# A change to a kernel

A Trainium2 kernel in raw Bass. Each change is traced through the code before it is run; then its result is given, and at the end why.

## The inputs

From the reference program:

~~~python
D_MODEL = 1024
BATCH = 1
SEQ = 512
DEPTH = 1
HEAD_DIM = 64
D_ATTN = D_MODEL // 2
N_ATTN_HEADS = D_ATTN // HEAD_DIM
D_RNN = D_MODEL - D_ATTN
LRU_BLOCK = 64
N_LRU_BLOCKS = D_RNN // LRU_BLOCK
D_MIX = D_ATTN + D_RNN
D_IN_PROJ = 3 * D_ATTN + 2 * D_RNN
DILATED_PATTERNS = ((128, 1), (512, 4), (2048, 16))
ATTN_BLOCK = 128
CONV_WIDTH = 4
LRU_C = 8.0
D_FF = 2816
FFN_RES_WEIGHT = 0.5
N_SUBLAYERS = 3
RMS_EPS = 1e-6
kernel_name = "hybrid_dilated_attn_rglru_macaron_block"
_drawn_inputs = setup_inputs
def setup_inputs(seed: int = 0) -> dict:
    key = jax.random.key(seed)
    ks = jax.random.split(key, 20)
    f32 = jnp.float32
    nrm = lambda k, shape, fan_in: jax.random.normal(k, shape, f32) * (fan_in ** -0.5)
    u = jax.random.uniform(ks[17], (DEPTH, D_RNN), f32, minval=0.9, maxval=0.999)
    return {
        "x": jax.random.normal(ks[0], (BATCH, SEQ, D_MODEL), f32),
        "c": jax.random.normal(ks[1], (BATCH, D_MODEL), f32),
        "w_ada": 0.5 * nrm(ks[2], (DEPTH, D_MODEL, N_SUBLAYERS * 3 * D_MODEL), D_MODEL),
        "b_ada": 0.01 * jax.random.normal(ks[3], (DEPTH, N_SUBLAYERS * 3 * D_MODEL), f32),
        "norm_gain": 1.0 + 0.05 * jax.random.normal(ks[4], (DEPTH, 2 * N_SUBLAYERS, D_MODEL), f32),
        "ffn1_w_in": nrm(ks[5], (DEPTH, D_MODEL, 2 * D_FF), D_MODEL),
        "ffn1_w_out": nrm(ks[6], (DEPTH, D_FF, D_MODEL), D_FF),
        "mix_w_in": nrm(ks[7], (DEPTH, D_MODEL, D_IN_PROJ), D_MODEL),
        "conv_w": nrm(ks[8], (DEPTH, CONV_WIDTH, D_RNN), CONV_WIDTH),
        "conv_b": 0.01 * jax.random.normal(ks[9], (DEPTH, D_RNN), f32),
        "lru_w_x": nrm(ks[10], (DEPTH, N_LRU_BLOCKS, LRU_BLOCK, LRU_BLOCK), LRU_BLOCK),
        "lru_b_x": 0.01 * jax.random.normal(ks[11], (DEPTH, D_RNN), f32),
        "lru_w_a": nrm(ks[12], (DEPTH, N_LRU_BLOCKS, LRU_BLOCK, LRU_BLOCK), LRU_BLOCK),
        "lru_b_a": 0.01 * jax.random.normal(ks[13], (DEPTH, D_RNN), f32),
        "lru_lambda": jnp.log(u) - jnp.log1p(-u),
        "mix_w_out": nrm(ks[14], (DEPTH, D_MIX, D_MODEL), D_MIX),
        "ffn2_w_in": nrm(ks[15], (DEPTH, D_MODEL, 2 * D_FF), D_MODEL),
        "ffn2_w_out": nrm(ks[16], (DEPTH, D_FF, D_MODEL), D_FF),
    }
def setup_inputs(seed=0):
    import zlib
    import numpy as np
    out = dict(_drawn_inputs(seed))
    spreads = {}
    factors = {'conv_b': 3.66, 'lru_b_x': 23.944, 'lru_b_a': 40.567}
    for name, (base, spread) in spreads.items():
        noise = np.random.default_rng([zlib.crc32(name.encode()), seed]).standard_normal(out[name].shape)
        drawn = base * np.exp(spread * noise) if base else spread * noise
        out[name] = __import__('jax').numpy.asarray(drawn.astype(out[name].dtype))
    for name, factor in factors.items():
        out[name] = (out[name] * factor).astype(out[name].dtype)
    return out
~~~

## The kernel

This version passes the check below. Parts that the changes do not touch are left out, as marked.

~~~python
from contextlib import ExitStack
import numpy as np
import concourse.bass as bass
from concourse import mybir
D, S, FF, P = 1024, 512, 2816, 128
KD, KF = D // P, FF // P
DA = DR = D // 2
HD, HEADS = 64, 8
NT = S // P
CT = DR // P
TAPS = 4
EPS = 1e-6
F32, F32R, I32 = mybir.dt.float32, mybir.dt.float32r, mybir.dt.int32
ALU, ACT = mybir.AluOpType, mybir.ActivationFunctionType
SLOTS = 4
PHASES = [("ffn_in", KF, KD // 2), ("ffn_out", KD // 2, KF // 2), ("mix_in", 10, KD // 2),
          ("mix_out", KD // 2, KD // 2), ("ffn_in", KF, KD // 2), ("ffn_out", KD // 2, KF // 2)]
START = [0]
for _, g_, c_ in PHASES:
    START.append(START[-1] + g_ * c_)
USES = [[0] * SLOTS]
for _, g_, c_ in PHASES:
    USES.append([USES[-1][s] + g_ * len(range(s, c_, SLOTS)) for s in range(SLOTS)])
MIX_ORDER = [0, 2, 4, 6, 1, 3, 5, 8, 7, 9]
AT = {g: i for i, g in enumerate(MIX_ORDER)}
OUT_FIRST = [(0, 2), (0, 0), (1, 2), (1, 0), (0, 1), (1, 1), (0, 3), (1, 3)]
OUT_ORDER = [2, 0, 1, 3]
ADA_PE = 1
Y_AT = [94, 96, 104]
T_LAG, PV_LAG = 2, 4
Y_STEPS = [0, 24, 48]
TURNS = [("x", 0), ("x", 1), ("y", 0), ("x", 2), ("y", 1), ("x", 3), ("y", 2), ("y", 3)]
ADA_COLS = 9 * D // 512
NU = HEADS * NT
def back(ph, j):
    return (3, 3, 3, 7)[j] if j < 4 else 4
def locate(n):
    ph = max(i for i in range(6) if START[i] <= n)
    j = n - START[ph]
    g, c = divmod(j, PHASES[ph][2])
    slot = c % SLOTS
    behind_long = PHASES[ph][2] != 4 and g or PHASES[ph][2] == 4 and g == 0 and ph and PHASES[ph - 1][2] != 4
    b = back(ph, c) if behind_long else 4
    if ph in (0, 2, 4) and j < 8:
        g, c = j % 2, j // 2
    elif ph == 3:
        g, c = OUT_FIRST[j] if j < 8 else (g, OUT_ORDER[c])
    return ph, g, c, slot, b
def mixer_events():
    ev = {}
    def at(h, *e):
        ev.setdefault(h, []).append(e)
# ... lines 53 to 82 left out
EVENTS = mixer_events()
def build(nc, x, c, w_ada, b_ada, norm_gain, ffn1_w_in, ffn1_w_out, mix_w_in, conv_w, conv_b,
          lru_w_x, lru_b_x, lru_w_a, lru_b_a, lru_lambda, mix_w_out, ffn2_w_in, ffn2_w_out, out):
    ctx = ExitStack()
    with ctx:
        def sem(name):
            return ctx.enter_context(nc.semaphore(name))
        place = [-(-nc.sbuf_base // 32) * 32]
        def sb(name, shape, dt=F32, at=None):
            size = int(np.prod(shape[1:])) * 4
            off = place[0] if at is None else at
            if at is None:
                place[0] += -(-size // 32) * 32
            return nc.alloc_sbuf_tensor_at(name, shape, dt, offset=off)
# ... lines 97 to 124 left out
        ident = sb("ident", [P, P])
        mask = sb("mask", [P, S])
        wx = sb("wx", [P, CT, P])
        wa = sb("wa", [P, CT, P])
# ... lines 129 to 132 left out
        A = sb("A", [P, 3, KD])
        G = sb("G", [P, 3, KD])
# ... lines 135 to 139 left out
        rden = sb("rden", [P, 4, 1])
        assert place[0] <= nc.sbuf_usable_end, (place[0], nc.sbuf_usable_end)
        x_in = sb("x_in", [P, NT, D], at=y_at)
        att = sb("att", [P, 4, S], at=y_at)
# ... lines 144 to 157 left out
        ada0 = sb("ada0", [P, 4, KD, 512], at=arena)
        iot = sb("iot", [P, 3, S], I32, at=arena + 65536)
        cnt = sb("cnt", [P, 3, S], at=arena + 71680)
        rows_a = sb("rows_a", [120, P], at=arena + 77824)
        rows_b = sb("rows_b", [32, P], at=arena + 78336)
        rows_c = sb("rows_c", [KD, P], at=arena + 78848)
        assert arena + 73856 + 7 * 2048 <= arena_end
        xc = [lru[:, 0, :], lru[:, 1, :]]
        tx = [lru[:, 2, :], lru[:, 3, :]]
        aa = [lru[:, 4, :], lru[:, 5, :]]
        om = [lru[:, 6, :], hid_f[:, :]]
        ps = [ctx.enter_context(nc.psum_tensor(f"ps{i}", [P, 512], F32)) for i in range(8)]
# ... lines 170 to 173 left out
        x_loaded = [sem(f"x_loaded{t}") for t in range(NT)]
        ada0_in = [[sem(f"ada0_in{q}_{j}") for j in range(4)] for q in range(4)]
        ada0_done = sem("ada0_done")
        mod0_sum = sem("mod0_sum")
        mod0_ready = sem("mod0_ready")
        c_tr = sem("c_tr")
        c_ready = sem("c_ready")
        diag_ready = sem("diag_ready")
        wbd_in = sem("wbd_in")
        wbd_zero = sem("wbd_zero")
        out_done = sem("out_done")
        raw_in = [sem(f"raw_in{s}") for s in range(SLOTS)]
        ada_in = [sem(f"ada_in{s}") for s in range(SLOTS)]
        pool_consts = sem("pool_consts")
        pool_iota = sem("pool_iota")
        hi_done = sem("hi_done")
        lo_done = sem("lo_done")
        chunk_used = sem("chunk_used")
        cols_tr = sem("cols_tr")
        cols_ready = sem("cols_ready")
        tanh_c = sem("tanh_c")
        lam_abs = sem("lam_abs")
        silu_c_ready = sem("silu_c_ready")
        ada_done = sem("ada_done")
        ada_col = sem("ada_col")
        x_summed = sem("x_summed")
        x_tr = sem("x_tr")
        x0_ready = sem("x0_ready")
        xt_ready = sem("xt_ready")
        ss_ready = sem("ss_ready")
        rms_ready = sem("rms_ready")
# ... lines 205 to 255 left out
        def chunk_source(ph, g, c):
            if ph in w_in:
                v = w_in[ph].rearrange("(k p) (u f) -> p k u f", p=P, u=2)
                return [v[:, 2 * c + kk, :, bass.ds(g * P, P)] for kk in range(2)]
            if ph == 2:
                v = mix_w_in.rearrange("(k p) f -> p k f", p=P)
                return [v[:, 2 * c:2 * c + 2, MIX_ORDER[g] * 256:MIX_ORDER[g] * 256 + 256]]
            v = w_out[ph].rearrange("(k p) f -> p k f", p=P)
            return [v[:, 2 * c:2 * c + 2, bass.ds(g * 256, 256)]]
        def filled(ph, g, c):
            s = c % SLOTS
            per_group = len(range(s, PHASES[ph][2], SLOTS))
            before = sum(2 * (USES[q + 1][s] - USES[q][s]) if q in w_in else USES[q + 1][s] - USES[q][s]
                         for q in range(ph))
            each = 2 if ph in w_in else 1
            return 16 * (before + each * (c // SLOTS + 1)) + 16 * each * per_group * g
        def number(ph, g, c):
            return START[ph] + PHASES[ph][2] * g + c
        block = ctx.enter_context(nc.Block())
        @block.sync
        def _(sp_):
            def load(ph, g, c, s, n, b):
                if not isinstance(n, int) or n - b >= 0:
                    sp_.wait_ge(lo_done, n - b + 1)
                for kk, src in enumerate(chunk_source(ph, g, c)):
                    if ph in w_in:
                        dst = raw[:, s, kk * 256:kk * 256 + 256].rearrange("p (u f) -> p u f", u=2)
                    else:
                        dst = raw[:, s, :].rearrange("p (k f) -> p k f", k=2)
                    sp_.dma_start(dst, src).then_inc(raw_in[s], 16)
            def load_n(n):
                ph, g, c, s, b = locate(n)
                load(ph, g, c, s, n, b)
            def load_group(ph, g):
                for c in range(4):
                    load(ph, g, c, c, number(ph, g, c), 4)
            ada_v = w_ada.rearrange("(k p) n -> p k n", p=P)
            def load_ada(col, k, a):
                if not isinstance(a, int) or a >= SLOTS:
                    sp_.wait_ge(ada_done, a - (SLOTS - 1))
                sp_.dma_start(ada_raw[:, k % SLOTS, :], ada_v[:, k, bass.ds(col * 512, 512)])\
                    .then_inc(ada_in[k % SLOTS], 16)
# ... lines 298 to 353 left out
                sp_.dma_start(out[t * P:(t + 1) * P, :], x_out[:, t, :]).then_inc(out_done, 16)
            sp_.wait_ge(out_done, 16 * NT)
        @block.gpsimd
        def _(pool):
            nc.gpsimd.memset(ident[:], 0.0).then_inc(pool_consts, 1)
            pool.wait_ge(pool_consts, 1)
            nc.gpsimd.affine_select(out=ident[:], in_=ident[:], compare_op=ALU.not_equal, fill=1.0,
                                    base=0, pattern=[[-1, P]], channel_multiplier=1)\
                .then_inc(pool_consts, 1)
            nc.gpsimd.memset(ones[:], 1.0).then_inc(pool_consts, 1)
            nc.gpsimd.memset(eps[:], EPS).then_inc(pool_consts, 1)
            nc.gpsimd.iota(iot[:, 0, :], [[-1, S]], base=S - P, channel_multiplier=1)\
                .then_inc(pool_iota, 1)
            nc.gpsimd.memset(wx[:], 0.0)
            nc.gpsimd.memset(wa[:], 0.0).then_inc(wbd_zero, 1)
            def cut_lo_n(n):
                slot = locate(n)[3]
                pool.wait_ge(hi_done, n + 1)
                nc.gpsimd.tensor_tensor(w_lo[:, slot, :], raw[:, slot, :], w_hi[:, slot, :].bitcast(F32),
                                        ALU.subtract).then_inc(lo_done, 1)
            def add_x(s, k):
                pool.wait_ge(t_ready, 8 * s + k + 1)
                nc.gpsimd.tensor_tensor(xT[:, k, :], xT[:, k, :], y[:, k, :], ALU.add).then_inc(xt_ready, 1)
            for n in range(8):
                cut_lo_n(n)
            for s in range(2):
                n0 = START[2 * s + 2]
                if s == 0:
                    pool.wait_ge(lo_done, n0 + 2)
                else:
                    for n in range(START[2] + 8, n0 + 2):
                        cut_lo_n(n)
                cut_lo_n(n0 + 2)
                cut_lo_n(n0 + 3)
                for k in range(KD):
                    add_x(s, k)
                    if k >= 4:
                        cut_lo_n(n0 + k)
        @block.tensor
        def _(pe):
            def products(slot, kk, bank0, moving, start, stop):
                hi, lo = moving
                for b in range(2):
                    o = ps[bank0 + b][:, :]
                    col = kk * 256 + b * P
                    wh, wl = w_hi[:, slot, col:col + P], w_lo[:, slot, col:col + P]
                    nc.tensor.matmul(o, wh, hi, start=start, stop=False)
                    nc.tensor.matmul(o, wh, lo, start=False, stop=False)
                    last = nc.tensor.matmul(o, wl, hi, start=False, stop=stop)
                return last
            def last_chunk(n, slot, k0, hi, lo):
                pe.wait_ge(lo_done, n + 1)
                for b in range(2):
                    o = ps[2 + b][:, :]
                    for kk in range(2):
                        col = kk * 256 + b * P
                        wh, wl = w_hi[:, slot, col:col + P], w_lo[:, slot, col:col + P]
                        nc.tensor.matmul(o, wh, hi[:, k0 + kk, :], start=False, stop=False)
                        nc.tensor.matmul(o, wh, lo[:, k0 + kk, :], start=False, stop=False)
                        last = nc.tensor.matmul(o, wl, hi[:, k0 + kk, :], start=False, stop=kk == 1)
                    last.then_inc(tile_done if b == 0 else chunk_used, 1)
            def keep_warm(n):
                for _ in range(n):
                    nc.tensor.matmul(bank_mod[:, 384:512], ones[:, :], ident[:, :], start=True, stop=True)
            def over_h(n, slot, c, parity, h_tiles=None):
                pe.wait_ge(lo_done, n + 1)
                for kk in range(2):
                    k = 2 * c + kk
                    if h_tiles is not None:
                        pe.wait_ge(h_ready, h_tiles + k + 1)
                    last = products(slot, kk, 2 * parity, (h_hi[:, k, :], h_lo[:, k, :]), k == 0,
                                    k == KD - 1)
                last.then_inc(chunk_used, 1)
            def sum_mod(col, pieces):
                pe.wait_ge(ada_done, pieces)
                for j in range(4):
                    dst = bank_mod[:, bass.ds(4 * col + j, 1)]
                    last = nc.tensor.matmul(dst, ada_acc[:, 0, j * P:(j + 1) * P], ones[:, 0:1],
                                            start=True, stop=True)
                last.then_inc(ada_col, 1)
            def sum_tiles(s):
                parts = [yacc, gyacc[:, 0, :], gyacc[:, 1, :]] if s < 2 else [yacc]
                pe.wait_ge(y_step, Y_STEPS[s] + (24 if s < 2 else 6))
                for t in range(NT):
                    for q, part in enumerate(parts):
                        nc.tensor.matmul(bank_stat[:, 3 * t + q:3 * t + q + 1], part[:, t * P:(t + 1) * P],
                                         ones[:, 0:1], start=(t == 0 and q == 0), stop=False,
                                         skip_group_check=True)
# ... lines 442 to 470 left out
            def spread(j):
                pe.wait_ge(diag_ready, j + 1)
                bank = bank_tr if j in (2, 4) else bank_r
                nc.tensor.matmul(bank[:, :], ones[:, :], (diag_y if j % 2 else diag_x)[:, :, :],
                                 start=True, stop=True)\
                    .then_inc(rstd_ready, 1)
# ... lines 477 to 499 left out
                def group(g, parity):
                    pe.wait_ge(hid_f_done, g + (KF * f - 1))
                    for c in range(4):
                        over_h(4 * g + (n0 + c), c, c, parity)
# ... lines 504 to 584 left out
            def vtr(t):
                pe.wait_ge(mix_evac, AT[4 + t // 2] + 1)
                if t == 2:
                    pe.wait_ge(lru_a_done, 2)
                elif t:
                    pe.wait_ge(v_ready, t)
                for j in range(NT):
                    last = nc.tensor.transpose(bank_g[:, j * P:(j + 1) * P], vT[:, t % 2, j * P:(j + 1) * P],
                                               ident[:, :])
                last.then_inc(v_tr, 1)
# ... lines 595 to 630 left out
            def gate(t, w, n):
                pe.wait_ge(conv_done, t + 1)
                if n % 4 == 0:
                    pe.wait_ge(wbd_in, 64)
                    pe.wait_ge(v_ready, n // 2 + 2)
                elif n % 2:
                    pe.wait_ge(tx_done, n // 2 + 1)
                else:
                    pe.wait_ge(lru_a_done, n // 2)
                nc.tensor.matmul(bank_g[:, :], w[:, t, :], xc[t % 2], start=True, stop=True)\
                    .then_inc(gate_done, 1)
            for hp in range(112):
                n = START[2] + hp // 2
                ph, g, c, slot, _ = locate(n)
# ... lines 645 to 696 left out
        def _(act):
            def cut(s, n, b, loaded):
                act.wait_ge(raw_in[s], loaded)
                if not isinstance(n, int) or n - b >= 0:
                    act.wait_ge(chunk_used, n - b + 1)
                nc.scalar.activation(w_hi[:, s, :], raw[:, s, :], ACT.Copy).then_inc(hi_done, 1)
            def cut_hi_n(n):
                ph, _, _, s, b = locate(n)
                g, j = divmod(n - START[ph], PHASES[ph][2])
                cut(s, n, b, filled(ph, g, j))
            def cut_hi_group(ph, g, chunks=range(4)):
                for c in chunks:
                    cut(c, number(ph, g, c), 4, filled(ph, g, c))
            def root(j, src, wait_sem, value):
                act.wait_ge(wait_sem, value)
                nc.scalar.activation(rms[:, j % 2, :], src, ACT.Sqrt, bias=eps[:, 0:1],
                                     scale=1.0 / D).then_inc(rms_ready, 1)
            y_ss = bank_stat[:, 0:3 * NT].rearrange("p (t q) -> p t q", q=3)[:, :, 0]
            def turn(i):
                what, r = TURNS[i]
                act.wait_ge(out_tr, i + 1)
                dst = x_out if what == "x" else y_out
                for u in range(2):
                    nc.scalar.activation(dst[:, 2 * u:2 * u + 2, 256 * r:256 * r + 256],
                                         ps[6 + u][:, :].rearrange("p (t f) -> p t f", t=2), ACT.Copy)\
                        .then_inc(turned, 1)
            def cut_h(s, k):
                act.wait_ge(h_scaled, 8 * s + k + 1)
                m = 24 * s + k
                nc.scalar.activation(h_hi[:, k, :], tmp[:, k % 3, :], ACT.Identity,
                                     bias=mod[:, m:m + 1]).then_inc(h_hi_done, 1)
            def cut_all_h(s, n0):
                for k in range(KD):
                    if k >= 4:
                        cut_hi_n(n0 + k)
                    cut_h(s, k)
            def swiglu(f, g, parity, first):
                ahead = 7 if isinstance(g, int) and g == 0 else 4
                act.wait_ge(chunk_used, 4 * g + (START[4 * f] + ahead))
                if not first:
                    act.wait_ge(hid_f_done, KF * f + g)
                nc.scalar.activation(tmp[:, 0, :], ps[2 * parity][:, :], ACT.Tanh, scale=0.5)\
                    .then_inc(tanh_done, 1)
                act.wait_ge(hid_f_done, KF * f + g + 1)
                dst = hid_hi[:, g, :] if isinstance(g, int) else hid_hi[:, bass.ds(g, 1), :]
                src = hid_f[:, :] if isinstance(g, int) else hid_f[:, :].rearrange("p (o s) -> p o s", o=1)
                nc.scalar.activation(dst, src, ACT.Copy).then_inc(hid_hi_done, 1)
# ... lines 744 to 751 left out
                def square(m):
                    if m >= 2:
                        act.wait_ge(y_step, Y_STEPS[s] + (4 * (m - 2) + 2 if s < 2 else m - 1))
                    nc.scalar.activation(sq[:, m % 2, :], ps[2 * (g % 2) + m % 2][:, :], ACT.Square)\
                        .then_inc(ysq_done, 1)
                def scale(m):
                    nc.scalar.activation(y[:, m, :], ps[2 * (g % 2) + m % 2][:, :], ACT.Identity,
                                         scale=G[:, s, m:m + 1]).then_inc(y_done, 1)
# ... lines 760 to 770 left out
            def load_root_table():
                nc.scalar.activation(warm[:, :], eps[:, :], ACT.Sqrt)
# ... lines 773 to 849 left out
            def vtr(t):
                act.wait_ge(v_tr, t + 1)
                nc.scalar.activation(v_nat[:, :, t * P:(t + 1) * P],
                                     bank_g[:, :].rearrange("p (j f) -> p j f", j=NT), ACT.Copy)\
                    .then_inc(v_ready, 1)
# ... lines 855 to 872 left out
            def gate_x(t):
                act.wait_ge(gate_done, 2 * t + 1)
                if t >= 2:
                    act.wait_ge(scan_done, t - 1)
                nc.scalar.activation(tx[t % 2], bank_g[:, :], ACT.Tanh, bias=half_b[:, 0, t:t + 1],
                                     scale=0.5).then_inc(tx_done, 1)
# ... lines 879 to 891 left out
            def roots(pair):
                act.wait_ge(om_done, 2 * pair + 2)
                for b in range(2):
                    nc.scalar.activation(om[b], om[b], ACT.Sqrt).then_inc(sqrt_done, 1)
            def gelu(t):
                act.wait_ge(mix_evac, AT[8 + t // 2] + 1)
                if t:
                    act.wait_ge(gel_done, t)
                nc.scalar.activation(tmp[:, 2, :], gel[:, t, :], ACT.Square).then_inc(gsq_done, 1)
            def gelu_t(t):
                act.wait_ge(gu_done, t + 1)
                nc.scalar.activation(tmp[:, 2, :], tmp[:, 2, :], ACT.Tanh,
                                     scale=float(np.sqrt(2 / np.pi))).then_inc(gt_done, 1)
            def rec(t):
                act.wait_ge(rec_f_done, t + 1)
                nc.scalar.activation(mix_hi[:, 4 + t, :], gel[:, t, :], ACT.Copy).then_inc(rec_hi_done, 1)
            def run_events(hp):
                for e, arg in EVENTS.get(hp, ()):
                    if e == "evac":
                        evac(arg)
# ... lines 912 to 925 left out
                    elif e == "rec":
                        rec(arg)
            for hp in range(112):
                n = START[2] + hp // 2
                if hp >= 10 and hp % 2 == 0 and n < START[4] - 1:
                    cut_hi_n(n + 3)
                if hp == 90:
                    load_root_table()
                if hp in Y_AT:
                    take_y(1, 3, Y_AT.index(hp))
                run_events(hp)
            take_y(1, 3, 3)
            cut_hi_n(START[4] + 2)
# ... lines 939 to 945 left out
        def _(dve):
            steps = [0]
            def link(ins):
                steps[0] += 1
                ins.then_inc(dve_step, 1)
                dve.wait_ge(dve_step, steps[0])
            def cut(s, n):
                dve.wait_ge(hi_done, n + 1)
                nc.vector.tensor_tensor(w_lo[:, s, :], raw[:, s, :], w_hi[:, s, :].bitcast(F32),
                                        ALU.subtract).then_inc(lo_done, 1)
            def cut_lo_n(n):
                cut(locate(n)[3], n)
            def cut_lo_group(ph, g, chunks=range(4)):
                for c in chunks:
                    cut(c, number(ph, g, c))
            def ada(col, k, a):
# ... lines 962 to 964 left out
                if k == 0:
                    if not isinstance(col, int) or col > 4:
                        dve.wait_ge(ada_col, col - 4)
                    nc.vector.tensor_scalar(acc, ada_raw[:, s, :], silu_c[:, 2, 0:1], None, ALU.mult)\
                        .then_inc(ada_done, 1)
                else:
                    dve.wait_ge(ada_done, a)
                    nc.vector.scalar_tensor_tensor(acc, ada_raw[:, s, :], silu_c[:, 2, k:k + 1], acc,
                                                   ALU.mult, ALU.add).then_inc(ada_done, 1)
            def finish_mod(lo, hi, count):
                dve.wait_ge(ada_col, count)
                link(nc.vector.tensor_tensor(mod[:, lo:hi], bank_mod[:, lo:hi], cols_a[:, lo:hi], ALU.add))
            def make_a(s):
                return nc.vector.scalar_tensor_tensor(A[:, s, :], mod[:, 24 * s + 8:24 * s + 16], 1.0,
                                                      cols_a[:, 72 + 16 * s:80 + 16 * s], ALU.add, ALU.mult)
            def make_g(s):
                link(nc.vector.scalar_tensor_tensor(G[:, s, :], mod[:, 24 * s + 16:24 * s + 24], 1.0,
                                                    cols_a[:, 80 + 16 * s:88 + 16 * s], ALU.add, ALU.mult))
                if s != 1:
                    link(nc.vector.tensor_scalar(G[:, s, :], G[:, s, :], 0.5, None, ALU.mult))
                nc.vector.tensor_tensor(gg[:, s, :, 1], G[:, s, :], G[:, s, :], ALU.mult)\
                    .then_inc(g_ready, 1)
            def invert_rms(j):
                dve.wait_ge(rms_ready, j + 1)
                link(nc.vector.reciprocal(rms[:, j % 2, :], rms[:, j % 2, :]))
            def make_diag(j):
                diag = diag_y if j % 2 else diag_x
                for t in range(NT):
                    last = nc.vector.tensor_scalar(diag[:, t, :], ident[:, :], rms[:, j % 2, t:t + 1], None,
                                                   ALU.mult)
                last.then_inc(diag_ready, 1)
            def scale_h(s, k):
                if k >= 3:
                    dve.wait_ge(h_ready, 8 * s + k - 2)
                bank = bank_tr if s else bank_r
                nc.vector.scalar_tensor_tensor(tmp[:, k % 3, :], xT[:, k, :], A[:, s, k:k + 1],
                                               bank[:, :], ALU.mult, ALU.mult).then_inc(h_scaled, 1)
            def rest_h(s, k):
                dve.wait_ge(h_hi_done, 8 * s + k + 1)
                m = 24 * s + k
                nc.vector.scalar_tensor_tensor(h_lo[:, k, :], tmp[:, k % 3, :], mod[:, m:m + 1],
                                               h_hi[:, k, :].bitcast(F32), ALU.add,
                                               ALU.subtract).then_inc(h_ready, 1)
            def next_h(s, n0):
# ... lines 1009 to 1012 left out
                link(nc.vector.tensor_tensor(new, stat[:, :, 1], r, ALU.mult))
                link(nc.vector.scalar_tensor_tensor(new, stat[:, :, 2], 2.0, new, ALU.mult, ALU.add))
                link(nc.vector.tensor_tensor(new, new, r, ALU.mult))
                link(nc.vector.tensor_tensor(new, new, x_ss[:, :], ALU.add))
                nc.vector.tensor_scalar(x_ss[:, :], new, 0.0, None, ALU.max).then_inc(ss_ready, 1)
                make_diag(2 * s + 1)
                invert_rms(2 * s + 2)
                make_diag(2 * s + 2)
                def scale_y(k):
                    nc.vector.tensor_tensor(y[:, k, :], y[:, k, :], bank_r[:, :], ALU.mult)\
                        .then_inc(t_ready, 1)
# ... lines 1024 to 1036 left out
            def silu_up(f, g, parity):
                dve.wait_ge(tanh_done, KF * f + g + 1)
                nc.vector.scalar_tensor_tensor(tmp[:, 1, :], tmp[:, 0, :], 1.0, ps[2 * parity][:, :],
                                               ALU.add, ALU.mult).then_inc(silu_done, 1)
                dve.wait_ge(silu_done, KF * f + g + 1)
                if not isinstance(g, int) or g:
                    dve.wait_ge(hid_ready, KF * f + g)
                nc.vector.scalar_tensor_tensor(hid_f[:, :], tmp[:, 1, :], 0.5, ps[2 * parity + 1][:, :],
                                               ALU.mult, ALU.mult).then_inc(hid_f_done, 1)
            def cut_hid(f, g):
                dve.wait_ge(hid_hi_done, KF * f + g + 1)
                if isinstance(g, int):
                    o, i0, i1 = hid_lo[:, g, :], hid_f[:, :], hid_hi[:, g, :].bitcast(F32)
                else:
                    o, i1 = hid_lo[:, bass.ds(g, 1), :], hid_hi[:, bass.ds(g, 1), :].bitcast(F32)
                    i0 = hid_f[:, :].rearrange("p (o s) -> p o s", o=1)
                nc.vector.tensor_tensor(o, i0, i1, ALU.subtract).then_inc(hid_ready, 1)
            def add_y(s, g):
                for b in range(2):
# ... lines 1056 to 1063 left out
                    if m == 0:
                        nc.vector.tensor_scalar(yacc[:, :], sq[:, b, :], 1.0, None, ALU.mult)\
                            .then_inc(y_step, 1)
                    elif m < 6:
                        nc.vector.tensor_tensor(yacc[:, :], yacc[:, :], sq[:, b, :], ALU.add)\
                            .then_inc(y_step, 1)
                    if s == 2:
                        continue
                    if m == 0:
                        nc.vector.tensor_scalar(gyacc[:, 0, :], sq[:, b, :], gg[:, s, m, 1:2], None,
                                                ALU.mult).then_inc(y_step, 1)
                    elif m < 6:
                        nc.vector.scalar_tensor_tensor(gyacc[:, 0, :], sq[:, b, :], gg[:, s, m, 1:2],
                                                       gyacc[:, 0, :], ALU.mult, ALU.add)\
                            .then_inc(y_step, 1)
                    dve.wait_ge(y_done, 8 * s + m + 1)
                    nc.vector.tensor_tensor(xgy[:, b, :], xT[:, m, :], y[:, m, :], ALU.mult)\
                        .then_inc(y_step if m < 6 else xgy_done, 1)
                    if m < 6:
# ... lines 1083 to 1085 left out
                        else:
                            nc.vector.tensor_tensor(gyacc[:, 1, :], gyacc[:, 1, :], xgy[:, b, :], ALU.add)\
                                .then_inc(y_step, 1)
            def ffn(f):
# ... lines 1090 to 1146 left out
            link(nc.vector.scalar_tensor_tensor(silu_c[:, 0, :], silu_c[:, 0, :], 1.0, silu_c[:, 1, :],
                                                ALU.add, ALU.mult))
            nc.vector.tensor_scalar(silu_c[:, 2, :], silu_c[:, 0, :], 0.5, None, ALU.mult)\
                .then_inc(silu_c_ready, 1)
            dve.wait_ge(silu_c_ready, 1)
            def softplus():
                dve.wait_ge(tanh_c, 2)
                link(nc.vector.tensor_scalar(sp[:, 3, :], sp[:, 1, :], 2.0, None, ALU.add))
                link(nc.vector.reciprocal(sp[:, 3, :], sp[:, 3, :]))
                link(nc.vector.tensor_tensor(sp[:, 3, :], sp[:, 3, :], sp[:, 1, :], ALU.mult))
                link(nc.vector.tensor_tensor(sp[:, 4, :], sp[:, 3, :], sp[:, 3, :], ALU.mult))
                link(nc.vector.memset(sp[:, 5, :], 1.0 / 17))
                for n in (15, 13, 11, 9, 7, 5, 3, 1):
                    link(nc.vector.tensor_tensor(sp[:, 5, :], sp[:, 5, :], sp[:, 4, :], ALU.mult))
                    link(nc.vector.tensor_scalar(sp[:, 5, :], sp[:, 5, :], 1.0 / n, None, ALU.add))
                link(nc.vector.tensor_tensor(sp[:, 5, :], sp[:, 5, :], sp[:, 3, :], ALU.mult))
                link(nc.vector.tensor_scalar(sp[:, 2, :], sp[:, 2, :], 0.0, 0.5, ALU.max, ALU.mult))
                link(nc.vector.tensor_tensor(sp[:, 5, :], sp[:, 5, :], sp[:, 2, :], ALU.add))
                link(nc.vector.tensor_scalar(sp[:, 6, :], sp[:, 5, :], 8.0, None, ALU.mult))
                link(nc.vector.tensor_scalar(sp[:, 7, :], sp[:, 5, :], -8.0, None, ALU.mult))
                link(nc.vector.tensor_scalar(half_b[:, 0, :], cols_b[:, 28:32], 0.5, None, ALU.mult))
                link(nc.vector.tensor_scalar(half_b[:, 1, :], cols_b[:, 32:36], 0.5, None, ALU.mult))
            def make_mask():
                dve.wait_ge(pool_iota, 1)
                for n, bits in ((1, 3), (2, 15)):
                    link(nc.vector.tensor_scalar(iot[:, n, :], iot[:, 0, :], bits, None, ALU.bitwise_and))
                link(nc.vector.tensor_copy(cnt[:, 0, :], iot[:, 0, :]))
                link(nc.vector.tensor_scalar(cnt[:, 1, :], cnt[:, 0, :], 128.0, None, ALU.is_le))
                for n in (1, 2):
                    link(nc.vector.tensor_copy(cnt[:, 2, :], iot[:, n, :]))
                    link(nc.vector.scalar_tensor_tensor(cnt[:, 1, :], cnt[:, 2, :], 0.0, cnt[:, 1, :],
                                                        ALU.is_equal, ALU.add))
                link(nc.vector.scalar_tensor_tensor(cnt[:, 1, :], cnt[:, 0, :], 0.0, cnt[:, 1, :],
                                                    ALU.is_ge, ALU.mult))
                link(nc.vector.tensor_scalar(mask[:, :], cnt[:, 1, :], 0.0, -8e30, ALU.is_equal, ALU.mult))
                for n in (2, 3):
                    link(nc.vector.tensor_scalar(cnt[:, 2, :], cnt[:, 1, :], float(n), float(8 * np.log(n)),
                                                 ALU.is_equal, ALU.mult))
                    link(nc.vector.tensor_tensor(mask[:, :], mask[:, :], cnt[:, 2, :], ALU.add))
            def ada0_quarter(q):
                acc = ada_acc[:, q % 2, :]
                if q >= 2:
                    dve.wait_ge(mod0_sum, q - 1)
                for k in range(KD - ADA_PE):
                    if k % 2 == 0:
                        dve.wait_ge(ada0_in[q][k // 2], 32)
                    if k == 0:
                        last = nc.vector.tensor_scalar(acc, ada0[:, q, k, :], silu_c[:, 2, 0:1], None,
                                                       ALU.mult)
                    else:
                        last = nc.vector.scalar_tensor_tensor(acc, ada0[:, q, k, :], silu_c[:, 2, k:k + 1],
                                                              acc, ALU.mult, ALU.add)
                    if k < KD - ADA_PE - 1:
                        link(last)
                last.then_inc(ada0_done, 1)
            def mod0_quarter(q):
                bank = (bank_mod, bank_tr)[q % 2]
                dve.wait_ge(mod0_sum, q + 1)
                two = lambda v: v.rearrange("p (m k) -> p m k", m=2)[:, :, 2 * q:2 * q + 2]
                link(nc.vector.tensor_tensor(two(mod[:, 0:16]), bank[:, 0:4].rearrange("p (m k) -> p m k", m=2),
                                             two(cols_a[:, 0:16]), ALU.add))
                k = 2 * q
                nc.vector.scalar_tensor_tensor(A[:, 0, k:k + 2], mod[:, 8 + k:10 + k], 1.0,
                                               cols_a[:, 72 + k:74 + k], ALU.add, ALU.mult)\
                    .then_inc(mod0_ready, 1)
                dve.wait_ge(mod0_ready, q + 1)
            make_mask()
            invert_rms(0)
            make_diag(0)
            ada0_quarter(0)
            dve.wait_ge(cols_tr, 1)
            link(nc.vector.tensor_copy(cols_b[:, 8:40], bank_tr[:, 128:160]))
            nc.vector.tensor_copy(cols_a[:, :], bank_tr[:, 0:120]).then_inc(cols_ready, 1)
            dve.wait_ge(cols_ready, 1)
            lam = cols_b[:, 36:40]
            link(nc.vector.tensor_scalar(sp[:, 2, :], lam, -1.0, None, ALU.mult))
            nc.vector.tensor_tensor(sp[:, 0, :], sp[:, 2, :], lam, ALU.max).then_inc(lam_abs, 1)
            for q in range(4):
                if q < 3:
                    ada0_quarter(q + 1)
                mod0_quarter(q)
                if q == 0:
# ... lines 1229 to 1233 left out
                rest_h(0, 2 * q + 1)
            ffn(0)
            next_h(0, START[2])
            softplus()
            finish_mod(48, 72, 14)
            link(make_a(2))
            make_g(2)
            for t in range(CT):
                last = nc.vector.memset(xr[:, t, 0:3], 0.0)
            last.then_inc(xr_zero, 1)
            def att_step(i):
                if i < NU:
                    qt = i % NT
                    w = (qt + 1) * P
                    dve.wait_ge(s_done, i + 1)
                    if i >= 4:
                        dve.wait_ge(pt_done, i - 3)
                    nc.vector.tensor_tensor_reduce(out=att[:, i % 4, 0:w], in0=bank_s[:, 0:w],
                                                   in1=mask[:, S - w:S], scale=-1.0 / 8, scalar=3e38,
                                                   op0=ALU.add, op1=ALU.min,
                                                   accum_out=neg_max[:, i % 4, :]).then_inc(negs_done, 1)
                if 1 <= i <= NU:
                    u = i - 1
                    w = (u % NT + 1) * P
                    dve.wait_ge(exp_done, u + 1)
                    link(nc.vector.reciprocal(rden[:, u % 4, :], den[:, u % 4, :]))
                    nc.vector.tensor_scalar(att[:, u % 4, 0:w], att[:, u % 4, 0:w], rden[:, u % 4, :],
                                            None, ALU.mult).then_inc(p_ready, 1)
                if i % 8 == (7 + PV_LAG) % 8 and i >= 7 + PV_LAG:
                    p = (i - 7 - PV_LAG) // 8
                    dve.wait_ge(o_hi_done, p + 1)
                    nc.vector.tensor_tensor(mix_lo[:, p, :], bank_o[:, :], mix_hi[:, p, :].bitcast(F32),
                                            ALU.subtract).then_inc(o_lo_done, 1)
            def conv(t):
# ... lines 1268 to 1271 left out
                link(nc.vector.tensor_scalar(xc[t % 2], xr[:, t, 0:S], cols_b[:, w:w + 1],
                                             cols_b[:, 24 + t:25 + t], ALU.mult, ALU.add))
                for tap in range(1, TAPS):
                    w += CT
                    last = nc.vector.scalar_tensor_tensor(xc[t % 2], xr[:, t, tap:tap + S],
                                                          cols_b[:, w:w + 1], xc[t % 2], ALU.mult, ALU.add)
                    if tap < TAPS - 1:
                        link(last)
                last.then_inc(conv_done, 1)
            def om_step(t):
                dve.wait_ge(lru_a_done, t + 1)
                link(nc.vector.tensor_tensor(om[t % 2], aa[t % 2], aa[t % 2], ALU.mult))
                nc.vector.scalar_tensor_tensor(om[t % 2], om[t % 2], 1.0, tmp[:, 1, :], ALU.add,
                                               ALU.mult).then_inc(om_done, 1)
            def scan(t):
                b = t % 2
                dve.wait_ge(tx_done, t + 1)
                dve.wait_ge(conv_done, t + 1)
                link(nc.vector.scalar_tensor_tensor(tx[b], tx[b], 1.0, xc[b], ALU.add, ALU.mult))
                dve.wait_ge(sqrt_done, t + 1)
                link(nc.vector.scalar_tensor_tensor(tx[b], tx[b], 0.5, om[b], ALU.mult, ALU.mult))
                nc.vector.tensor_tensor_scan(xr[:, t, 3:3 + S], aa[b], tx[b], 0.0, ALU.mult,
                                             ALU.add).then_inc(scan_done, 1)
            def gelu(t):
                dve.wait_ge(gsq_done, t + 1)
                link(nc.vector.tensor_scalar(tmp[:, 2, :], tmp[:, 2, :], 0.044715, 1.0, ALU.mult, ALU.add))
                nc.vector.tensor_tensor(tmp[:, 2, :], tmp[:, 2, :], gel[:, t, :], ALU.mult)\
                    .then_inc(gu_done, 1)
            def gelu_t(t):
                dve.wait_ge(gt_done, t + 1)
                nc.vector.scalar_tensor_tensor(gel[:, t, :], tmp[:, 2, :], 1.0, gel[:, t, :], ALU.add,
                                               ALU.mult).then_inc(gel_done, 1)
            def rec(t):
                dve.wait_ge(gel_done, t + 1)
                dve.wait_ge(scan_done, t + 1)
                nc.vector.scalar_tensor_tensor(gel[:, t, :], xr[:, t, 3:3 + S], 0.5, gel[:, t, :],
                                               ALU.mult, ALU.mult).then_inc(rec_f_done, 1)
            def rec_lo(t):
                dve.wait_ge(rec_hi_done, t + 1)
                nc.vector.tensor_tensor(mix_lo[:, 4 + t, :], gel[:, t, :], mix_hi[:, 4 + t, :].bitcast(F32),
                                        ALU.subtract).then_inc(rec_ready, 1)
            for hp in range(112):
                n = START[2] + hp // 2
                if hp in Y_AT:
                    if hp == Y_AT[0]:
                        dve.wait_ge(scan_done, 4)
                    add_y(1, Y_AT.index(hp))
                for e, arg in EVENTS.get(hp, ()):
                    if e == "att":
                        att_step(arg)
                    elif e == "conv":
                        conv(arg)
                    elif e == "om":
                        om_step(arg)
                    elif e == "scan":
                        scan(arg)
                    elif e == "gelu":
                        gelu(arg)
# ... lines 1330 to 1342 left out
            for t in range(NT):
                for lo, hi, part in ((0, 768, y_out[:, t, 0:768]),
                                     (768, D, ps[6 + t // 2][:, (t % 2) * 256:(t % 2) * 256 + 256])):
                    nc.vector.scalar_tensor_tensor(x_out[:, t, lo:hi], part, rms[:, 1, t:t + 1],
                                                   x_out[:, t, lo:hi], ALU.mult, ALU.add)\
                        .then_inc(out_v, 1)
_INS = ["x", "c", "w_ada", "b_ada", "norm_gain", "ffn1_w_in", "ffn1_w_out", "mix_w_in", "conv_w", "conv_b",
        "lru_w_x", "lru_b_x", "lru_w_a", "lru_b_a", "lru_lambda", "mix_w_out", "ffn2_w_in", "ffn2_w_out"]
def kernel(**inputs):
# ... lines 1352 to 1357 left out
    for name in _INS:
        a = _np.ascontiguousarray(inputs[name])
        arrays[f"in_{name}"] = a
        ap = nc.dram_tensor(f"in_{name}", a.shape, _mybir.dt.from_np(a.dtype), kind="ExternalInput").ap()
        args.append(ap[0])
    out = nc.dram_tensor("out_y", (1, S, D), _mybir.dt.float32, kind="ExternalOutput").ap()
# ... lines 1364 to 1367 left out
~~~

## The check

Each version is built for the chip and then run in the instruction-level simulator with its race detector on. The run must end, and the outputs must be finite and agree with the reference within bounds. A version can fail by a data race, a semaphore race, a deadlock, NaN or inf, wrong values, a read of memory that it has not written, or a refusal by the build. The simulator fills memory that was never written with NaN and refuses most reads of bytes that still belong to an earlier tile.

## Change 1, to the kernel above

~~~diff
--- before.py
+++ after.py
@@ -186,6 +186,8 @@
         ada_in = [sem(f"ada_in{s}") for s in range(SLOTS)]
         pool_consts = sem("pool_consts")
         pool_iota = sem("pool_iota")
+        mask_bits = sem("mask_bits")
+        pool_step = sem("pool_step")
         hi_done = sem("hi_done")
         lo_done = sem("lo_done")
         chunk_used = sem("chunk_used")
@@ -271,6 +273,7 @@
             return 16 * (before + each * (c // SLOTS + 1)) + 16 * each * per_group * g
         def number(ph, g, c):
             return START[ph] + PHASES[ph][2] * g + c
+        MASK_STEPS = 15
         block = ctx.enter_context(nc.Block())
         @block.sync
         def _(sp_):
@@ -366,6 +369,28 @@
                 .then_inc(pool_iota, 1)
             nc.gpsimd.memset(wx[:], 0.0)
             nc.gpsimd.memset(wa[:], 0.0).then_inc(wbd_zero, 1)
+            steps = [0]
+            def link(ins):
+                steps[0] += 1
+                ins.then_inc(pool_step, 1)
+                pool.wait_ge(pool_step, steps[0])
+            def make_mask():
+                pool.wait_ge(mask_bits, 1)
+                link(nc.gpsimd.tensor_copy(cnt[:, 0, :], iot[:, 0, :]))
+                link(nc.gpsimd.tensor_scalar(cnt[:, 1, :], cnt[:, 0, :], 128.0, None, ALU.is_le))
+                for n in (1, 2):
+                    link(nc.gpsimd.tensor_copy(cnt[:, 2, :], iot[:, n, :]))
+                    link(nc.gpsimd.tensor_scalar(cnt[:, 2, :], cnt[:, 2, :], 0.0, None, ALU.is_equal))
+                    link(nc.gpsimd.tensor_tensor(cnt[:, 1, :], cnt[:, 1, :], cnt[:, 2, :], ALU.add))
+                link(nc.gpsimd.tensor_scalar(cnt[:, 2, :], cnt[:, 0, :], 0.0, None, ALU.is_ge))
+                link(nc.gpsimd.tensor_tensor(cnt[:, 1, :], cnt[:, 1, :], cnt[:, 2, :], ALU.mult))
+                link(nc.gpsimd.tensor_scalar(mask[:, :], cnt[:, 1, :], 0.0, -8e30, ALU.is_equal, ALU.mult))
+                for n in (2, 3):
+                    link(nc.gpsimd.tensor_scalar(cnt[:, 2, :], cnt[:, 1, :], float(n), float(8 * np.log(n)),
+                                                 ALU.is_equal, ALU.mult))
+                    link(nc.gpsimd.tensor_tensor(mask[:, :], mask[:, :], cnt[:, 2, :], ALU.add))
+            make_mask()
+            assert steps[0] == MASK_STEPS
             def cut_lo_n(n):
                 slot = locate(n)[3]
                 pool.wait_ge(hi_done, n + 1)
@@ -1166,23 +1191,6 @@
                 link(nc.vector.tensor_scalar(sp[:, 7, :], sp[:, 5, :], -8.0, None, ALU.mult))
                 link(nc.vector.tensor_scalar(half_b[:, 0, :], cols_b[:, 28:32], 0.5, None, ALU.mult))
                 link(nc.vector.tensor_scalar(half_b[:, 1, :], cols_b[:, 32:36], 0.5, None, ALU.mult))
-            def make_mask():
-                dve.wait_ge(pool_iota, 1)
-                for n, bits in ((1, 3), (2, 15)):
-                    link(nc.vector.tensor_scalar(iot[:, n, :], iot[:, 0, :], bits, None, ALU.bitwise_and))
-                link(nc.vector.tensor_copy(cnt[:, 0, :], iot[:, 0, :]))
-                link(nc.vector.tensor_scalar(cnt[:, 1, :], cnt[:, 0, :], 128.0, None, ALU.is_le))
-                for n in (1, 2):
-                    link(nc.vector.tensor_copy(cnt[:, 2, :], iot[:, n, :]))
-                    link(nc.vector.scalar_tensor_tensor(cnt[:, 1, :], cnt[:, 2, :], 0.0, cnt[:, 1, :],
-                                                        ALU.is_equal, ALU.add))
-                link(nc.vector.scalar_tensor_tensor(cnt[:, 1, :], cnt[:, 0, :], 0.0, cnt[:, 1, :],
-                                                    ALU.is_ge, ALU.mult))
-                link(nc.vector.tensor_scalar(mask[:, :], cnt[:, 1, :], 0.0, -8e30, ALU.is_equal, ALU.mult))
-                for n in (2, 3):
-                    link(nc.vector.tensor_scalar(cnt[:, 2, :], cnt[:, 1, :], float(n), float(8 * np.log(n)),
-                                                 ALU.is_equal, ALU.mult))
-                    link(nc.vector.tensor_tensor(mask[:, :], mask[:, :], cnt[:, 2, :], ALU.add))
             def ada0_quarter(q):
                 acc = ada_acc[:, q % 2, :]
                 if q >= 2:
@@ -1210,7 +1218,10 @@
                                                cols_a[:, 72 + k:74 + k], ALU.add, ALU.mult)\
                     .then_inc(mod0_ready, 1)
                 dve.wait_ge(mod0_ready, q + 1)
-            make_mask()
+            dve.wait_ge(pool_iota, 1)
+            nc.vector.tensor_scalar(iot[:, 1, :], iot[:, 0, :], 3, None, ALU.bitwise_and)
+            nc.vector.tensor_scalar(iot[:, 2, :], iot[:, 0, :], 15, None, ALU.bitwise_and)\
+                .then_inc(mask_bits, 1)
             invert_rms(0)
             make_diag(0)
             ada0_quarter(0)
@@ -1246,6 +1257,8 @@
                     qt = i % NT
                     w = (qt + 1) * P
                     dve.wait_ge(s_done, i + 1)
+                    if i == 0:
+                        dve.wait_ge(pool_step, MASK_STEPS)
                     if i >= 4:
                         dve.wait_ge(pt_done, i - 3)
                     nc.vector.tensor_tensor_reduce(out=att[:, i % 4, 0:w], in0=bank_s[:, 0:w],
@@ -1311,7 +1324,6 @@
                 nc.vector.tensor_tensor(mix_lo[:, 4 + t, :], gel[:, t, :], mix_hi[:, 4 + t, :].bitcast(F32),
                                         ALU.subtract).then_inc(rec_ready, 1)
             for hp in range(112):
-                n = START[2] + hp // 2
                 if hp in Y_AT:
                     if hp == Y_AT[0]:
                         dve.wait_ge(scan_done, 4)
~~~

### Trace

1. Hunks in order.
 a. Two new semaphores, `mask_bits` and `pool_step`.
 b. `MASK_STEPS = 15`.
 c. The Pool block gains `link`, `make_mask()` and an assert, placed after the memsets of `wx` and `wa` and before `cut_lo_n(0)`. It touches `iot`, `cnt`, `mask`.
 d. The DVE `make_mask` is removed, with its `pool_iota` wait and its `link` waits on `dve_step`.
 e. Its call becomes a `pool_iota` wait and two `bitwise_and` ops into `iot[:, 1, :]` and `iot[:, 2, :]`, the second incrementing `mask_bits`.
 f. `att_step(0)` waits `pool_step` for 15.
 g. `n = START[2] + hp // 2` leaves the DVE mixer loop.

2. Count of Pool steps. `tensor_copy` and `is_le` give 2. The loop over `(1, 2)` has three links per trip: 5 after the first, 8 after the second. `is_ge` and `mult` make 10. The write of `mask` is 11. The loop over `(2, 3)` has two per trip: 13, then 15. The assert holds, and `dve.wait_ge(pool_step, MASK_STEPS)` names the last add into `mask`. Only Pool increments `pool_step`, once per linked instruction, so value 15 cannot be met any other way.

3. Does Pool read `iot` before it is written? `iot[:, 0, :]` is written by Pool's `iota`, with `.then_inc(pool_iota, 1)`. DVE does `dve.wait_ge(pool_iota, 1)`, reads plane 0, and writes planes 1 and 2. Pool does `pool.wait_ge(mask_bits, 1)` before copying plane 0 to `cnt[:, 0, :]`. So plane 0 is ordered through DVE back to Pool, which also answers the warning in the Trainium skill's GPSIMD page that consecutive Pool instructions are no barrier between cores.

4. Only the second `bitwise_and` increments. Can plane 1 still be in flight when `mask_bits` reaches 1? Both ops are on VectorE, whose next op does not start until the pipe empties, by the Trainium skill's VectorE page. That page's warning concerns an op that reads its predecessor's output on the same engine with no semaphore; here the second op reads plane 0 and writes plane 2. The outside reader waits on completion of the later op, which starts after the earlier has drained. In addition, Pool reads plane 1 only after two linked steps. This closes.

5. Pool chain values. Step 1: `cnt0` = float of `iot0`. Step 2: `cnt1 = cnt0 <= 128`. For n = 1: `cnt2 = iot1`, then `cnt2 = (cnt2 == 0)`, then `cnt1 += cnt2`; the removed instruction did `(cnt2 == 0) + cnt1`, the same. For n = 2 the same with `& 15`; `cnt2` is overwritten after the previous add has been waited for. Then `cnt2 = (cnt0 >= 0)` and `cnt1 *= cnt2`, equal to the old fused form. `mask = (cnt1 == 0) * -8e30`, then log terms for counts 2 and 3: `cnt2 = (cnt1 == 2) * 8 ln 2`, added. In-place ops read and write the same element. Every input is finite and written, and each dependent pair has a `pool.wait_ge` between.

6. Operand legality. All Pool operands are in SBUF: `iot` is int32, `cnt` and `mask` fp32, each `[P, S]`. No PSUM, which GPSIMD cannot touch. `tensor_copy` and `tensor_tensor` are listed as GPSIMD operations. The Trainium skill does not say whether `tensor_scalar` with compares is accepted on GPSIMD; no rule refusing it is met, so some uncertainty remains. The bit operations stay on VectorE, and the fused `scalar_tensor_tensor` was split into plain ops.

7. Overlays. `iot` occupies arena bytes 65536 to 71679, `cnt` 71680 to 77823, `rows_a` starts at 77824, and `ada0` is 4 × 8 × 512 × 4 = 65536 bytes, ending where `iot` starts. So none of these overlap. Can a later arena tenant overwrite `cnt` while Pool still works? Formerly DVE finished it early in its own queue. The placement of `hid_hi`, `hid_lo` and `lru` is left out. For the FFN: `swiglu(0, 0)` waits `chunk_used` for 7 (`ahead = 7`), PE's `over_h` waits `lo_done` for `n + 1`, and cuts 0 to 7 are Pool's, issued after step 15 has been waited for. So the first `hid_hi` write, and `cut_hid` behind `hid_hi_done`, follow the mask by semaphore. The mixer's `lru` buffers come later still. Even an overlap is ordered.

8. Middle trip of that chain: g = 10 needs `chunk_used` at 44, still behind Pool's first cut. DVE's cut of n = 8 waits `hi_done` 9, whose ACT cut waits `chunk_used` 5, so `lo_done` had reached 5 by then. DVE's increments therefore cannot stand in for Pool's first cut.

9. Deadlock: Pool now waits for DVE before cutting chunk 0. Does DVE need `lo_done` to reach its `mask_bits` increment? The printed lines before it concern `silu_c`; the wait for `pool_iota` is met by an earlier Pool instruction. `invert_rms(0)`, `ada0_quarter` and `ffn(0)` follow the increment. ACT can stall on `chunk_used` only for n of 4 or more. SP's `load` waits `lo_done` only for n of 4 or more; its opening order is left out, so whether such a load precedes `x` or `c` cannot be seen. No cycle appears in the printed lines.

10. First read of `mask`: `att_step(0)` takes `mask[:, S - w:S]` with w = 128. `pool_step` is waited there; i = 4 and i = 31 follow in the same queue, after that wait. `mask` has its own allocation before the overlays, so nothing printed rewrites it.

11. Removed waits. `make_diag(0)` reads `ident`, written by Pool before `iota`; `dve.wait_ge(pool_iota, 1)` is retained ahead of it. `rms` is guarded by `rms_ready`, and `silu_c` by `dve.wait_ge(silu_c_ready, 1)`. `dve_step` counts follow the shorter `steps[0]` automatically; every printed wait on it is inside `link`.

12. The removed `n`: the printed DVE loop uses `hp`, `EVENTS` and `Y_AT` only; its tail is partly left out. Pool cuts chunks through `START[4] + 1` in that stretch, so DVE has no printed need of `n`. Pool's `steps` and `link` are local to its function and do not disturb DVE's.

13. Weighing. The riskiest new access is the cross-engine read of `mask` in `att_step(0)`, closed by `dve.wait_ge(pool_step, MASK_STEPS)`; the overlay question is closed by `lo_done` leading to `chunk_used`. What remains is builder acceptance of the Pool compares and the hidden order of SP loads. The forecast is that the version passes.

Verdict before the run: it passes the check (chance of passing: 84 in 100).

### Result

The version passed the check.

## Why change 1 passed

A near version was refused by the build:

~~~text
ValueError: I-949: Engine Pool is invalid for TensorScalarPtr instruction. Must be DVE. A scalar_tensor_tensor runs only on the Vector engine (DVE), and the compiler refuses the program. Use nc.vector.scalar_tensor_tensor
  line 1376, in kernel: build(nc, *args, out[0])
  line 359, in build: @block.gpsimd
  line 392, in _: make_mask()
  line 383, in make_mask: link(nc.gpsimd.scalar_tensor_tensor(cnt[:, 1, :], cnt[:, 2, :], 0.0, cnt[:, 1, :],
~~~

From that version to this one:

~~~diff
--- before.py
+++ after.py
@@ -274,5 +274,5 @@
         def number(ph, g, c):
             return START[ph] + PHASES[ph][2] * g + c
-        MASK_STEPS = 12
+        MASK_STEPS = 15
         block = ctx.enter_context(nc.Block())
         @block.sync
@@ -381,8 +381,8 @@
                 for n in (1, 2):
                     link(nc.gpsimd.tensor_copy(cnt[:, 2, :], iot[:, n, :]))
-                    link(nc.gpsimd.scalar_tensor_tensor(cnt[:, 1, :], cnt[:, 2, :], 0.0, cnt[:, 1, :],
-                                                        ALU.is_equal, ALU.add))
-                link(nc.gpsimd.scalar_tensor_tensor(cnt[:, 1, :], cnt[:, 0, :], 0.0, cnt[:, 1, :],
-                                                    ALU.is_ge, ALU.mult))
+                    link(nc.gpsimd.tensor_scalar(cnt[:, 2, :], cnt[:, 2, :], 0.0, None, ALU.is_equal))
+                    link(nc.gpsimd.tensor_tensor(cnt[:, 1, :], cnt[:, 1, :], cnt[:, 2, :], ALU.add))
+                link(nc.gpsimd.tensor_scalar(cnt[:, 2, :], cnt[:, 0, :], 0.0, None, ALU.is_ge))
+                link(nc.gpsimd.tensor_tensor(cnt[:, 1, :], cnt[:, 1, :], cnt[:, 2, :], ALU.mult))
                 link(nc.gpsimd.tensor_scalar(mask[:, :], cnt[:, 1, :], 0.0, -8e30, ALU.is_equal, ALU.mult))
                 for n in (2, 3):
~~~

The place where it could most easily break is the move of the mask arithmetic to Pool. On DVE each count update was one fused `nc.vector.scalar_tensor_tensor`. The near version kept that form as `nc.gpsimd.scalar_tensor_tensor`, and the message refuses it: "Engine Pool is invalid for TensorScalarPtr instruction. Must be DVE". That rule comes from the message.

The passing lines use `tensor_scalar` with `ALU.is_equal` or `ALU.is_ge` into `cnt[:, 2, :]`, then `tensor_tensor` with `ALU.add` or `ALU.mult` into `cnt[:, 1, :]`. The values are the same, and the build accepts both forms on Pool. Three fused instructions become six, so the linked count goes from 12 to 15. `MASK_STEPS = 15` and the assert follow it.

The hand-offs are explicit in the code. `pool.wait_ge(mask_bits, 1)` orders the `iot` reads, each Pool step waits on `pool_step`, and `dve.wait_ge(pool_step, MASK_STEPS)` stands before the first read of `mask`. Pool issues its first `cut_lo_n(0)` only after the mask is complete, and the feed-forward work waits on that cut. The run of this version shows no race or deadlock in the simulator; on a chip it is not run.

The trace in hindsight. Steps 2, 5 and 6 decided it: 15 linked steps, equal values, and the fused form gone from Pool. Step 4 is false where it says the later op "starts after the earlier has drained". The VectorE page says a next op that is not held starts earlier, and that DRAIN is no data-visibility fence. Both ops start in partition 0, so nothing printed holds the second; the pass shows only that the simulator accepts the single increment.

Step 6 left open whether Pool takes `tensor_scalar` with compares; the build settles that it does. Steps 7, 9 and 12 touched left-out lines: the overlay places, SP's opening order and the loop tail. The pass shows no failure there in the simulator.

To carry over. When vector work moves to Pool, check each instruction form against what the builder allows on Pool: here `scalar_tensor_tensor` had to be split into `tensor_scalar` and `tensor_tensor`. Then recount any semaphore total that the split changes.
